# A change to a kernel

A Trainium2 kernel in raw Bass. Each change is traced through the code before it is run; then its result is given, and at the end why.

## The inputs

From the reference program:

~~~python
D_MODEL = 2048
BATCH = 1
SEQ = 256
DEPTH = 2
HEAD_DIM = 128
GRID_W = 64
BLOCK = 128
EPS = 1e-6
A_HEADS = 8
NA_ROWS = 8
NA_COLS = 16
B_Q_HEADS = 8
B_KV_HEADS = 2
AXIAL_THETA = 10000.0
C_Q_HEADS = 12
C_KV_HEADS = 4
C_WINDOW = 128
C_SIDE_BLOCKS = -(-C_WINDOW // BLOCK)
D_DILATIONS = ((128, 1), (512, 4), (2048, 16))
D_GROUPS = len(D_DILATIONS)
D_SLOTS = 4
D_Q_HEADS = D_GROUPS * D_SLOTS
ROPE_THETA = 500000.0
ROPE_DIMS = HEAD_DIM // 4
FFN_HIDDEN = ((-(-8 * D_MODEL // 3)) + 255) // 256 * 256
N_EVEN = (DEPTH + 1) // 2
N_ODD = DEPTH // 2
AB_IN = (3 * A_HEADS + B_Q_HEADS + 2 * B_KV_HEADS) * HEAD_DIM
AB_OUT = (A_HEADS + B_Q_HEADS) * HEAD_DIM
CD_IN = (C_Q_HEADS + 2 * C_KV_HEADS + D_Q_HEADS + 2 * D_SLOTS) * HEAD_DIM
CD_OUT = (C_Q_HEADS + D_SLOTS) * HEAD_DIM
kernel_name = "hybrid_natten_axial_window_dilated_encoder"
_drawn_inputs = setup_inputs
def setup_inputs(seed: int = 0) -> dict:
    key = jax.random.key(seed)
    ks = jax.random.split(key, 20)
    nrm = lambda k, shape, sc: jax.random.normal(k, shape, jnp.float32) * sc
    gain = lambda k, shape: 1.0 + 0.05 * jax.random.normal(k, shape, jnp.float32)
    return {
        "x": nrm(ks[0], (BATCH, SEQ, D_MODEL), 1.0),
        "attn_norm": gain(ks[1], (DEPTH, D_MODEL)),
        "ffn_norm": gain(ks[2], (DEPTH, D_MODEL)),
        "ab_w_in": nrm(ks[3], (N_EVEN, D_MODEL, AB_IN), D_MODEL ** -0.5),
        "ab_w_out": nrm(ks[4], (N_EVEN, AB_OUT, D_MODEL), AB_OUT ** -0.5),
        "a_q_norm": gain(ks[5], (N_EVEN, HEAD_DIM)),
        "a_k_norm": gain(ks[6], (N_EVEN, HEAD_DIM)),
        "a_rpb": nrm(ks[7], (N_EVEN, A_HEADS, 2 * NA_ROWS - 1, 2 * NA_COLS - 1), 0.5),
        "b_q_norm": gain(ks[8], (N_EVEN, HEAD_DIM)),
        "b_k_norm": gain(ks[9], (N_EVEN, HEAD_DIM)),
        "cd_w_in": nrm(ks[10], (N_ODD, D_MODEL, CD_IN), D_MODEL ** -0.5),
        "cd_w_out": nrm(ks[11], (N_ODD, CD_OUT, D_MODEL), CD_OUT ** -0.5),
        "c_q_norm": gain(ks[12], (N_ODD, HEAD_DIM)),
        "c_k_norm": gain(ks[13], (N_ODD, HEAD_DIM)),
        "c_sink": nrm(ks[14], (N_ODD, C_Q_HEADS), 0.5),
        "d_q_norm": gain(ks[15], (N_ODD, HEAD_DIM)),
        "d_k_norm": gain(ks[16], (N_ODD, HEAD_DIM)),
        "w_gate": nrm(ks[17], (DEPTH, D_MODEL, FFN_HIDDEN), D_MODEL ** -0.5),
        "w_up": nrm(ks[18], (DEPTH, D_MODEL, FFN_HIDDEN), D_MODEL ** -0.5),
        "w_down": nrm(ks[19], (DEPTH, FFN_HIDDEN, D_MODEL), FFN_HIDDEN ** -0.5),
    }
def setup_inputs(seed=0):
    import zlib
    import numpy as np
    out = dict(_drawn_inputs(seed))
    spreads = {}
    factors = {'attn_norm': 2.739,
     'a_q_norm': 5.45,
     'a_k_norm': 6.192,
     'b_q_norm': 8.0,
     'b_k_norm': 8.0,
     'c_q_norm': 8.0,
     'c_k_norm': 8.0,
     'c_sink': 8.0,
     'd_q_norm': 8.0,
     'd_k_norm': 8.0}
    for name, (base, spread) in spreads.items():
        noise = np.random.default_rng([zlib.crc32(name.encode()), seed]).standard_normal(out[name].shape)
        drawn = base * np.exp(spread * noise) if base else spread * noise
        out[name] = __import__('jax').numpy.asarray(drawn.astype(out[name].dtype))
    for name, factor in factors.items():
        out[name] = (out[name] * factor).astype(out[name].dtype)
    return out
~~~

## The kernel

This version passes the check below. Parts that the changes do not touch are left out, as marked.

~~~python
from contextlib import ExitStack
import concourse.bass as bass
from concourse import mybir
F32 = mybir.dt.float32
F32R = mybir.dt.float32r
BF16 = mybir.dt.bfloat16
ALU = mybir.AluOpType
ACT = mybir.ActivationFunctionType
AX = mybir.AxisListType
P = 128
SEQ = 256
TOK = SEQ // P
D_MODEL = 2048
FFN = 5632
DH = 128
N = 512
KC = D_MODEL // P
HC = FFN // P
XT = D_MODEL // N
HT = FFN // N
EPS = 1e-6
SCALE = DH ** -0.5
LOWEST = -2.0 ** 127
RING = 4
LEAD = RING - 1
UC = 2
KU = KC // UC
DOWN_UNITS = [(k, 2) for k in range(0, 20, 2)] + [(k, 1) for k in range(20, 24)] + [(k, 2) for k in range(24, HC, 2)]
DU = len(DOWN_UNITS)
assert DU % RING == 0 and KU % RING == 0 and sum(n for _, n in DOWN_UNITS) == HC
PAIRS = HC // 2
SEVEN = ((6, 9, 12, 15, 18), (3, 6, 9, 12, 15, 18))
SEVENS = [(d, p) for d in range(2) for p in SEVEN[d]]
PLAIN_END = 19
TWIN_UNITS = [(j, p) for p in range(PLAIN_END) for j in range(2)]
TWIN_UNITS += [(j, p) for j in range(2) for p in range(PLAIN_END, PAIRS)]
TU = len(TWIN_UNITS)
TWIN_END = [max(i for i, (tile, _) in enumerate(TWIN_UNITS) if tile == j) for j in range(2)]
SEVEN_END = 2 * SEVEN[0][-1] + 1
assert SEVEN[0][-1] == SEVEN[1][-1] and TU % RING == 0 and SEVEN_END + LEAD < TWIN_END[0] + LEAD
UP_PAIRS = KU
UP_PLAIN_END = 6
UP_UNITS = [(j, p) for p in range(UP_PLAIN_END) for j in range(2)]
UP_UNITS += [(j, p) for j in range(2) for p in range(UP_PLAIN_END, UP_PAIRS)]
UPU = len(UP_UNITS)
UP_END = [max(i for i, (tile, _) in enumerate(UP_UNITS) if tile == j) for j in range(2)]
UP_SEVEN = (2, 5)
UP_QUADS = len(UP_SEVEN)
# ... lines 49 to 55 stand in the diff
CD_TILES = [(8, "k_d", 0), (5, "q_d", 0), (6, "q_d", 4), (7, "q_d", 8), (3, "k_c", 0), (4, "v_c", 0),
            (0, "q_c", 0), (1, "q_c", 4), (2, "q_c", 8), (9, "v_d", 0)]
AB_MOVED = 12
AB_ITEMS = ([("b", h, 26 + 3 * h + (h == 1), None, 36 + 3 * h + (h == 1)) for h in range(8)]
            + [("a", h, t, None, t + 10) for h, t in enumerate((50, 53, 56, 59))]
            + [("a", h, t, t + 4, t + 6) for h, t in zip(range(4, 8), (72, 73, 74, 75))])
CD_ITEMS = ([("d", s, 43 + 4 * s, None, pv) for s, pv in enumerate((82, 83, 84, 87))]
            + [("c", h, t, t + 4, pv) for h, (t, pv) in enumerate(
                ((63, 69), (65, 71), (67, 73), (69, 75), (71, 77), (73, 79), (74, 80), (75, 81),
                 (79, 85), (81, 86), (82, 88), (83, 89)))])
AB_CHUNKS = list(range(8, 16)) + list(range(8))
CD_CHUNKS = list(range(8)) + list(range(12, 16)) + list(range(8, 12))
CHUNK_OF = {"a": 0, "b": 8, "c": 0, "d": 12}
OUT_UNITS = [(n, k) for half in range(2) for n in range(2) for k in range(4 * half, 4 * half + 4)]
OUT_UNITS += [(n, k) for n in range(2, XT) for k in range(KU)]
OUT_END = [max(i for i, (tile, _) in enumerate(OUT_UNITS) if tile == n) for n in range(XT)]
PAIR_UNITS = 2 * KU
class Mixer:
    def __init__(self, layer, tiles, items, chunks, fills, heads_before, qk_before, finished_before, last_users):
        self.tiles, self.items, self.chunks = tiles, items, chunks
        self.ticks = KU * len(tiles) + PAIR_UNITS
        self.head0 = heads_before
        self.qk0 = qk_before
        self.qk_tiles = [p for p, (_, kind, _) in enumerate(tiles) if kind[0] in "qk"]
        self.v_tiles = [p for p, (_, kind, _) in enumerate(tiles) if "v" in kind]
        self.fill = {}
        for t in range(self.ticks):
            for n, (_, _, _, at, _) in enumerate(items):
                if t == at:
                    self.fill["p", n] = fills
                    fills += 1
        self.fills = fills
        self.qk_rank = {p: q for q, p in enumerate(self.qk_tiles)}
        self.move0 = qk_before + (2 + HT) * layer
        self.scale_rank = {p: n for n, p in enumerate(p for p in self.qk_tiles if tiles[p][1] in ("q_a", "q_b", "q_c"))}
        self.finished = finished_before
        self.finish_rank = {}
        for p in self.qk_tiles:
            if tiles[p][1][0] == "q" or tiles[p][1] == "k_a":
                self.finish_rank[p] = finished_before + len(self.finish_rank)
        self.pv = sorted(range(len(items)), key=lambda n: (items[n][4], n))
        self.pv_rank = {n: r for r, n in enumerate(self.pv)}
        self.banks, self.bank_waits = [], []
        last = dict(last_users)
        for n, (kind, h, *_) in enumerate(items):
            late = n - len(items) + (4 if layer == 0 else 8)
            self.banks.append([0, 1] if kind == "d" else [n % 3] if late < 0 else [2 + late % 2 * 2])
            waits = {}
            for b in self.banks[n]:
                if b in last:
                    what, count = last[b]
                    waits[what] = max(waits.get(what, 0), count)
                last[b] = {"a": ("biased", h + 1), "b": ("exp_done", heads_before + n + 1)}.get(
                    kind, ("negmax_ready", heads_before + n + 1))
            self.bank_waits.append(waits)
        self.last_users = last
    def moved(self, n):
        return self.items[n][3] is None
    def write_tick(self, n):
        return self.exp_tick(n) + 1 + RING + LEAD + 2
    def exp_tick(self, n):
        kind, _, at, *_ = self.items[n]
        return at + 2
# ... lines 119 to 135 left out
    for layer, (tiles, items, chunks) in enumerate(((AB_TILES, AB_ITEMS, AB_CHUNKS), (CD_TILES, CD_ITEMS, CD_CHUNKS))):
# ... lines 137 to 158 left out
def encoder(nc, x, attn_gain, ffn_gain, ab_w_in, ab_w_out, a_gain, a_bias, b_gain, cd_w_in, cd_w_out,
            cd_gain, cd_gain_rot, sink, w_gate, w_up, w_down, ident, ident16, masks, axial, partial, out):
    ph, mixers, n_units = plan()
    with ExitStack() as ctx:
# ... lines 163 to 207 left out
        stages = sb("stages", [P, 4, TOK, N])
# ... lines 209 to 266 left out
        unit_used = sem("unit_used")
# ... lines 268 to 313 left out
        combined = sem("combined")
# ... lines 315 to 319 left out
        extra_ready = sem("extra_ready")
# ... lines 321 to 343 left out
        def up_combination(layer, i):
            return i + (layer * UP_TILES - UP_FIRST)
# ... lines 346 to 424 left out
        def _(sp):
# ... lines 426 to 468 left out
            def move_hidden(layer, i, v):
                if v == BLOCKS_AT:
# ... lines 471 to 473 left out
                if v == BACK_AT:
# ... lines 475 to 578 left out
        def _(pe):
# ... lines 580 to 681 left out
            for layer in range(2):
# ... lines 683 to 730 left out
                def up_tile(i, odd, twin, first=False):
                    for idx, (j, p) in enumerate(UP_UNITS):
# ... lines 733 to 735 left out
                        elif idx == 0:
                            pe.wait_ge(acc_free[0], i * TOK + TOK * (pu["a"] - 1))
                            pe.wait_ge(acc_free[1], i * TOK + TOK * (pu["b"] - 1))
                            if twin or isinstance(i, int):
                                done = up_combination(layer, i) if twin else up_combination(layer, UP_LAST + 1)
                                pe.wait_ge(combined, done + 1)
                        if twin and p in UP_SEVEN:
                            if j == 0:
                                q = UP_SEVEN.index(p)
# ... lines 745 to 766 left out
                def plain_unit(d, i, j, p):
                    if p == 0 and j == 0 and d:
                        pe.wait_ge(combined, 2 * UP_TILES + d + 1)
# ... lines 770 to 804 left out
        def _(act):
# ... lines 806 to 849 left out
                        ins = nc.scalar.activation(dst, src, ACT.Copy, scale=gain_of(gain, n * 4, c))
                    ins.then_inc(t_hi, 1)
            def store(n):
                dst = out.rearrange("(t p) n -> p t n", p=P)
                for tok in range(TOK):
                    act.wait_ge(added, TOK * n + tok + 1)
                    act.dma_start(dst[:, tok, n * N:n * N + N], stage[n % 2][:, tok, :]).then_inc(stored, 16)
            def split_lower(u, slot):
                act.wait_ge(w_loaded[slot], loads(u, slot))
                act.wait_ge(unit_used, u - RING + 1)
                nc.scalar.activation(w_hi[:, slot, 1, :], w_raw[:, slot, 1, :], ACT.Copy).then_inc(hi_ready, 1)
            def sums_hi(s, half, sums):
                raw, high, _ = sums
                act.wait_ge(seven_used, s + 1)
                act.wait_ge(t13_summed if half == 0 else t24_summed, s + 1)
                two = slice(2 * half, 2 * half + 2)
                nc.scalar.activation(high[:, two, :], raw[:, two, :], ACT.Copy).then_inc(th_ready, 1)
            def rows_hi(r, high, raw, s):
                if s is not None:
                    act.wait_ge(seven_used, s + 1)
                act.wait_ge(s_summed, r + 1)
                nc.scalar.activation(high, raw, ACT.Copy).then_inc(s_hi_ready, 1)
            def twin_tiles():
                for d in range(XT // 2):
                    for i, (j, p) in enumerate(TWIN_UNITS):
                        u = twin_unit(d, i)
                        if p in SEVEN[d] and j == 1:
                            split_lower(u, i % RING)
                        else:
                            split(u, i % RING)
                        if d == 0:
                            finish_up(1, HT - 1, False, False, i)
                        if p in SEVEN[d] and j == 0:
                            rows_hi(down_rows(d, p), s_hi[:], s_raw[:], down_sum(d, p))
                            for half in range(2):
                                sums_hi(down_sum(d, p), half, DOWN_T)
                        if i == SEVEN_END + LEAD:
                            act.wait_ge(seven_used, down_sum(d, SEVEN[d][-1]) + 2)
                            if d:
                                act.wait_ge(x_combined, d)
                            nc.scalar.activation(stage[2][:, 0, :], seven_bank(d, 0), ACT.Copy).then_inc(p1_copied, 1)
                        if d == 1 and i in (1, LEAD + 2):
                            store(0 if i == 1 else 1)
                store(2)
                store(3)
            def silu(layer, i, odd, twin):
                pu = ph["up", layer]
                if twin:
                    act.wait_ge(acc_free[0], i * 2 + (2 * pu["a"] + 2))
                for tok in range(TOK):
                    if not twin:
                        tok_done(0, tok, i + (pu["a"] + 1), up_unit(layer, i, UP_END[0] + 1))
                    src = stage[2][:, tok, :] if twin else bank_of(odd, 0, tok)
                    ins = nc.scalar.activation(stage[2][:, tok, :], src, ACT.Silu, scale=rstd[:, 2 * layer + 1, tok:tok + 1])
                    if not twin:
                        ins.then_inc(acc_free[0], 1)
                if twin:
                    ins.then_inc(silu_ready, 1)
            def hidden_hi(layer, i):
                act.wait_ge(landed, up_move(layer, i) * 64 + 64)
                for c in range(4):
                    dst = ht_hi[:, bass.ds(i * 4 + c, 1), :].rearrange("p c t -> p (c t)")
                    ins = nc.scalar.activation(dst.rearrange("p (t a i) -> p t a i", t=TOK, a=4), turned_chunk(c), ACT.Copy)
# ... lines 913 to 919 stand in the diff
                    silu(layer, i, odd, twin)
                if idx == SPLIT_AT - 1:
                    hidden_hi(layer, i)
            def up_tile(layer, i, odd, twin, before, first=False):
                for idx, (j, p) in enumerate(UP_UNITS):
                    u = up_unit(layer, i, idx)
                    if twin and p in UP_SEVEN and j == 1:
                        split_lower(u, idx % RING)
                    else:
                        split(u, idx % RING)
                    if first:
                        if idx == LEAD + 2:
                            residual_ssq(layer, "out", XT - 1)
                        if idx == LEAD + 3:
                            residual_hi(layer, "out", XT - 1)
                        if idx in (10, 12):
                            rows_hi(UP_QUADS * layer + (idx - 10) // 2, up_s_hi[:, (idx - 10) // 2], up_s_raw, None)
                    else:
                        finish_up(layer, i - 1, not odd, before, idx)
# ... lines 939 to 945 stand in the diff
            def evacuate(layer, p):
                m, pi = mixers[layer], ph["in", layer]
                _, kind, h0 = m.tiles[p]
                if p == 0 and layer:
                    act.wait_ge(rstd_ready, 2 * layer + 1)
                    act.wait_ge(x_stored, RES["out", layer] + 1)
                raw = stage[m.raw_stage(p)] if kind[0] in "qk" else None
                if kind[0] in "qk" and m.qk_rank[p] > 1:
                    act.wait_ge(blocks_ready, m.move0 + m.qk_rank[p] - 1)
                for tok in range(TOK):
                    tok_done(0, tok, pi["a"] + p + 1, pi["u"] + KU * (p + 1))
                    scale = rstd[:, 2 * layer, tok:tok + 1]
                    acc = ACC[0][:, tok, :]
                    if kind == "kv_b":
                        nc.scalar.activation(v_b[:, tok, :], acc[:, 2 * DH:], ACT.Copy)
                        nc.scalar.activation(raw[:, tok, 0:2 * DH], acc[:, 0:2 * DH], ACT.Copy).then_inc(acc_free[0], 1)
                    elif kind[0] == "v":
                        dst = {"v_a": v_a, "v_c": v_c, "v_d": v_d}[kind][:, tok, h0 * DH:h0 * DH + N]
                        nc.scalar.activation(dst, acc, ACT.Copy, scale=scale).then_inc(acc_free[0], 1)
                    else:
                        nc.scalar.activation(raw[:, tok, :], acc, ACT.Copy, scale=scale).then_inc(acc_free[0], 1)
            def scale_first():
                act.wait_ge(rstd_ready, 1)
                act.wait_ge(acc_free[0], TOK)
                act.wait_ge(x_stored, RES["out", 0] + 1)
                raw = stage[mixers[0].raw_stage(0)]
                for tok in range(TOK):
                    nc.scalar.activation(raw[:, tok, 0:2 * DH], raw[:, tok, 0:2 * DH], ACT.Copy,
                                         scale=rstd[:, 0, tok:tok + 1])
                    nc.scalar.activation(v_b[:, tok, :], v_b[:, tok, :], ACT.Copy,
                                         scale=rstd[:, 0, tok:tok + 1]).then_inc(kv_scaled, 1)
            def attention(layer, t):
                m = mixers[layer]
                for n in m.pv:
                    kind, h, _, _, at = m.items[n]
                    if t == at + 1:
                        r = m.pv_rank[n]
                        act.wait_ge(o_full, m.head0 + r + 1)
                        nc.scalar.activation(by_parity(ht_hi[:, CHUNK_OF[kind] + h, :], kind), o_view(kind),
                                             ACT.Copy).then_inc(ot_hi_ready, 1)
                for q, p in enumerate(m.qk_tiles):
                    _, kind, h0 = m.tiles[p]
                    cols = 2 * DH if kind == "kv_b" else N
                    if t == m.qk_tick(p, 0):
                        act.wait_ge(acc_free[0], 2 * (ph["in", layer]["a"] + p + 1))
                        if kind == "kv_b":
                            act.wait_ge(kv_scaled, 2)
                        if m.qk0 + q:
                            act.wait_ge(hssq_ready, TOK * (m.qk0 + q))
                            act.wait_ge(blocks_ready, m.move0 + q)
                        nc.scalar.activation(stage[1][:, :, 0:cols], stage[m.raw_stage(p)][:, :, 0:cols],
                                             ACT.Square).then_inc(sq_ready, 1)
                    if p in m.finish_rank and t == m.block_tick(p) + 6:
                        act.wait_ge(landed, 64 * (m.move0 + q + 1))
                        if kind == "q_d":
                            src = land_sb[:].rearrange("p a t c i -> p a (t c) i")
                            dst = query_tile(kind, h0).rearrange("p s c (t a i) -> p s (c t) a i", t=TOK, a=4)
                            for par in range(2):
                                ins = nc.scalar.activation(dst[:, par], src[:, :, :, par::2].rearrange("p a g i -> p g a i"),
                                                           ACT.Copy)
                            ins.then_inc(qk_ready, 1)
                            continue
                        if kind != "k_a":
# ... lines 1009 to 1143 left out
        def _(dve):
# ... lines 1145 to 1151 left out
                if tok == 0:
                    dve.wait_ge(acc_done[pair], uses)
                else:
                    dve.wait_ge(unit_used, units)
            def fill_to_xt(hi_count, bank, chunk, gain, gain_col):
                dve.wait_ge(t_hi, hi_count)
                for c in range(2):
                    hi = xt_hi[:, bass.ds(chunk + c, 1), :].rearrange("p c t -> p (c t)")
                    lo = xt_lo[:, bass.ds(chunk + c, 1), :].rearrange("p c t -> p (c t)")
                    ins = nc.vector.scalar_tensor_tensor(out=lo, in0=t_bank(bank)[:, c, :],
                                                         scalar=gain_x[:, gain, bass.ds(gain_col + c, 1)],
                                                         in1=hi.bitcast(F32), op0=ALU.mult, op1=ALU.subtract)
                ins.then_inc(t_read[bank], 1)
            def residual_add(layer, name, n):
                dve.wait_ge(x_stored, n + (RES[name, layer] + 1))
                dve.wait_ge(ssq_done, n + XT * LN_OF[name, layer])
                if name == "out" and isinstance(n, int) and 1 <= n <= 2:
                    dve.wait_ge(blocks_ready, mixers[layer].move0 + len(mixers[layer].qk_tiles) + n)
                pair, use = residual_use(layer, name, n)
                for tok in range(TOK):
                    tok_done(pair, tok, use + 1, residual_units(layer, name, n))
                    ins = nc.vector.tensor_tensor(stage[0][:, tok, :], ACC[pair][:, tok, :],
                                                  x_res[:, tok, bass.ds(n * N, N)], ALU.add)
                    ins.then_inc(acc_free[pair], 1)
            def turn(layer, name, n, q):
                if q == 0:
                    dve.wait_ge(t_hi, n * 2 + ph[name, layer]["th"])
                    wait_residual(dve, layer, name, n)
                    if name == "out":
                        dve.wait_ge(blocks_out, 16 * (mixers[layer].move0 + len(mixers[layer].qk_tiles) + 2))
                src = stage[0].rearrange("p t (c r j) -> p r c t j", c=4, r=4)
                dst = turn_sb[:].rearrange("p c (t q i) -> p q c t i", t=TOK, q=4)
                for r in range(4):
                    ins = nc.vector.transpose(dst[32 * r:32 * r + 32, q], src[32 * q:32 * q + 32, r])
                if q == 3:
                    ins.then_inc(turned, 1)
            def residual_blocks(layer, n):
                m = mixers[layer]
                wait_residual(dve, layer, "out", n)
                blocks(m.move0 + len(m.qk_tiles) + n, stage[0], 4)
            def residual_lo(layer, name, n):
                gain = GAIN_OF[LN_OF[name, layer]]
                if moved(name, n):
                    dve.wait_ge(landed, 64 * (mixers[layer].move0 + len(mixers[layer].qk_tiles) + n + 1))
                else:
                    dve.wait_ge(turned, turn_count(layer, name, n))
                for half in range(2):
                    dve.wait_ge(t_hi, n * 2 + (ph[name, layer]["th"] + half + 1))
                    for c in range(2 * half, 2 * half + 2):
                        hi = xt_hi[:, bass.ds(n * 4 + c, 1), :].rearrange("p c t -> p (c t)").bitcast(F32)
                        lo = xt_lo[:, bass.ds(n * 4 + c, 1), :].rearrange("p c t -> p (c t)")
                        parts = [(lo, turn_sb[:, c, :], hi)]
                        if moved(name, n):
                            hi, lo = (v.rearrange("p (t a i) -> p t a i", t=TOK, a=4) for v in (hi, lo))
                            parts = [(lo[:, tok], landed_chunk(c)[:, tok], hi[:, tok]) for tok in range(TOK)]
                        for part, src, high in parts:
                            ins = nc.vector.scalar_tensor_tensor(out=part, in0=src,
                                                                 scalar=gain_x[:, gain, bass.ds(n * 4 + c, 1)],
                                                                 in1=high, op0=ALU.mult, op1=ALU.subtract)
                    ins.then_inc(tile_split, 1)
            def mean_square(ln):
                dve.wait_ge(ssq_done, XT * (ln + 1))
                nc.vector.tensor_reduce(msq[:], ssq[:], AX.X, ALU.add).then_inc(msq_ready, 1)
            def gate_sums(layer, i, odd):
                pu = ph["up", layer]
                for tok in range(TOK):
                    tok_done(0, tok, i + (pu["a"] + 1), up_unit(layer, i, UP_END[0] + 1))
                    nc.vector.tensor_tensor(stage[2][:, tok, :], bank_of(odd, 0, tok), stage[2][:, tok, :],
                                            ALU.add).then_inc(acc_free[0], 1)
            def up_sums(layer, i, odd):
                pu = ph["up", layer]
                for tok in range(TOK):
                    tok_done(1, tok, i + (pu["b"] + 1), up_unit(layer, i, UP_END[1] + 1))
                    nc.vector.tensor_tensor(stage[3][:, tok, :], bank_of(odd, 1, tok), stage[3][:, tok, :],
                                            ALU.add).then_inc(acc_free[1], 1)
            def hidden(layer, i, odd, twin):
                pu = ph["up", layer]
                if twin:
                    dve.wait_ge(silu_ready, up_combination(layer, i) + 1)
                    dve.wait_ge(acc_free[1], i * 2 + (2 * pu["b"] + 2))
                else:
                    dve.wait_ge(acc_free[0], i * 2 + (2 * pu["a"] + 2))
                for tok in range(TOK):
                    if not twin:
                        tok_done(1, tok, i + (pu["b"] + 1), up_unit(layer, i, UP_END[1] + 1))
                    ins = nc.vector.scalar_tensor_tensor(out=stage[2][:, tok, :],
                                                         in0=stage[3][:, tok, :] if twin else bank_of(odd, 1, tok),
                                                         scalar=rstd[:, 2 * layer + 1, tok:tok + 1],
                                                         in1=stage[2][:, tok, :], op0=ALU.mult, op1=ALU.mult)
                    if not twin:
                        ins.then_inc(acc_free[1], 1)
                if twin:
                    ins.then_inc(hidden_ready, 1)
                    dve.wait_ge(hidden_ready, up_combination(layer, i) + 1)
                else:
                    dve.wait_ge(acc_free[1], i * 2 + (2 * pu["b"] + 2))
                if not (isinstance(i, int) and i == 0):
                    dve.wait_ge(tile_split, i * 2 + (split_count(layer, "up", 0) - 1))
                blocks(up_move(layer, i), stage[2], 4)
            def hidden_lo(layer, i):
                dve.wait_ge(landed, up_move(layer, i) * 64 + 64)
                for c in range(4):
                    if c % 2 == 0:
                        dve.wait_ge(t_hi, i * 2 + (ph["up", layer]["th"] + c // 2 + 1))
                    hi, lo = (t[:, bass.ds(i * 4 + c, 1), :].rearrange("p c t -> p (c t)").rearrange(
                        "p (t a i) -> p t a i", t=TOK, a=4) for t in (ht_hi, ht_lo))
                    ins = nc.vector.tensor_tensor(lo, turned_chunk(c), hi.bitcast(F32), ALU.subtract)
# ... lines 1259 to 1269 stand in the diff
            def up_combine(layer, i, odd):
                c = up_combination(layer, i)
                dve.wait_ge(seven_used, up_sum(layer, i, UP_QUADS - 1) + 2)
                dve.wait_ge(blocks_ready, up_move(layer, i - 1) + 1)
                dve.wait_ge(p1_copied, c + 1)
                nc.vector.tensor_tensor(up_total, only_bank(odd, 2), stage[2][:, 0, :], ALU.add).then_inc(total_ready, 1)
                dve.wait_ge(total_ready, c + 1)
                nc.vector.tensor_tensor(stage[3][:, 0, :], only_bank(odd, 1), up_total, ALU.add)
                nc.vector.tensor_tensor(stage[2][:, 1, :], only_bank(odd, 3), up_total, ALU.add).then_inc(extra_ready, 1)
                dve.wait_ge(extra_ready, c + 1)
                nc.vector.tensor_tensor(stage[3][:, 1, :], only_bank(odd, 1), stage[2][:, 1, :],
                                        ALU.add).then_inc(combined, 1)
            def rotate_axial(which, n0, n1, n2):
                nh = n0.shape[2]
                cos = axial_sb[:, 2 * which].unsqueeze(2).broadcast_to([P, TOK, nh, DH])
                nc.vector.tensor_tensor(n1, n2, cos, ALU.mult)
                for tok in range(TOK):
                    for s in range(2):
                        pair = "p h (a s j) -> p h a s j"
                        dst = n0[:, tok].rearrange(pair, a=2, s=2)[:, :, :, s, :]
                        src = n2[:, tok].rearrange(pair, a=2, s=2)[:, :, :, 1 - s, :]
                        sin = axial_sb[:, 2 * which + 1, tok].rearrange("p (a s j) -> p a s j", a=2, s=2)[:, :, s, :]
                        ins = nc.vector.tensor_tensor(dst, src, sin.unsqueeze(1).broadcast_to([P, nh, 2, DH // 4]),
                                                      ALU.mult)
                step.then(ins)
                step.then(nc.vector.tensor_tensor(n0, n0, n1, ALU.add))
            def rotate_partial(which, dst, n1, n0, n2):
                cos = partial_sb[:, which, 0].unsqueeze(2).broadcast_to([P, TOK, 4, 32])
                nc.vector.tensor_tensor(n1, n2, cos, ALU.mult)
                for s in range(2):
                    sin = partial_sb[:, which, 1, :, 16 * s:16 * s + 16].unsqueeze(2).broadcast_to([P, TOK, 4, 16])
                    ins = nc.vector.tensor_tensor(n0[:, :, :, 16 * s:16 * s + 16], n2[:, :, :, 16 - 16 * s:32 - 16 * s],
                                                  sin, ALU.mult)
                step.then(ins)
                step.then(nc.vector.tensor_tensor(dst, n0, n1, ALU.add))
            def blocks(move, src, nh, by_head=False):
                if not isinstance(move, int) or move:
                    dve.wait_ge(blocks_out, move * 16)
                if nh == 2:
                    for tok in range(TOK):
                        dst = turn_sb[:, :, 64 * tok:64 * tok + 64].rearrange("p b (c i) -> p c b i", c=2)
                        ins = nc.vector.transpose(dst, src[:, tok, 0:2 * DH].rearrange("p (c b j) -> p c b j", c=2, b=4))
                elif by_head:
                    for tok in range(TOK):
                        dst = turn_sb[:].rearrange("p b (c t i) -> p t c b i", c=4, t=TOK)[:, tok]
                        ins = nc.vector.transpose(dst, src[:, tok].rearrange("p (c b j) -> p c b j", c=4, b=4))
                else:
                    dst = turn_sb[:].rearrange("p b (g i) -> p g b i", g=TOK * 4)
                    ins = nc.vector.transpose(dst, src[:].rearrange("p t (c b j) -> p (t c) b j", c=4, b=4))
                ins.then_inc(blocks_ready, 1)
            def head_squares(layer, q, nh):
                dve.wait_ge(sq_ready, mixers[layer].qk0 + q + 1)
                if mixers[layer].qk0 + q:
                    dve.wait_ge(hrstd_ready, TOK * (mixers[layer].qk0 + q))
                for tok in range(TOK):
                    nc.vector.tensor_reduce(head_ssq[:, tok:tok + 1, 0:nh], heads_of(stage[1], nh)[:, tok:tok + 1], AX.X,
                                            ALU.add).then_inc(hssq_ready, 1)
            def scale_heads(layer, q, dst, src):
                nh = dst.shape[2]
                for tok in range(TOK):
                    dve.wait_ge(hrstd_ready, TOK * (mixers[layer].qk0 + q) + tok + 1)
                    r = head_rstd[:, tok, 0:nh].unsqueeze(2).broadcast_to([P, nh, DH])
# ... lines 1332 to 1489 left out
                                                  ALU.add))
                a11, a12, a21, a22 = (a_of[:, c, tok * P:tok * P + P] for tok in range(TOK) for c in range(UC))
                nc.vector.tensor_tensor(s_of[:, 2, :], a21, a11, ALU.subtract)
                step.then(nc.vector.tensor_tensor(s_of[:, 0, :], a21, a22, ALU.add))
                step.then(nc.vector.tensor_tensor(s_of[:, 1, :], s_of[:, 0, :], a11, ALU.subtract))
                nc.vector.tensor_tensor(s_of[:, 3, :], a12, s_of[:, 1, :], ALU.subtract).then_inc(s_summed, 1)
            def row_lows(r, raw, high, low):
                dve.wait_ge(s_hi_ready, r + 1)
                nc.vector.tensor_tensor(low, raw, high.bitcast(F32), ALU.subtract).then_inc(s_ready, 1)
            def loads(u, slot):
                if isinstance(u, int):
                    return 16 * (u // RING + 1)
                return u * (16 // RING) + 16 - (16 // RING) * slot
            def weight_sums(u, a, s, sums):
                b = (a + 1) % RING
                raw = sums[0]
                dve.wait_ge(w_loaded[a], loads(u, a))
                dve.wait_ge(w_loaded[b], loads(u + 1, b))
                dve.wait_ge(tl_ready, s * 2 + 2)
                b12, b22 = w_raw[:, b, 0, :], w_raw[:, b, 1, :]
                nc.vector.tensor_tensor(raw[:, 0, :], b12, w_raw[:, a, 0, :], ALU.subtract)
                nc.vector.tensor_tensor(raw[:, 1, :], b12, b22, ALU.subtract).then_inc(t13_summed, 1)
                dve.wait_ge(t13_summed, s + 1)
                nc.vector.tensor_tensor(raw[:, 2, :], b22, raw[:, 0, :], ALU.subtract).then_inc(t2_summed, 1)
                dve.wait_ge(t2_summed, s + 1)
                nc.vector.tensor_tensor(raw[:, 3, :], w_raw[:, a, 1, :], raw[:, 2, :], ALU.subtract).then_inc(t24_summed, 1)
                dve.wait_ge(t24_summed, s + 1)
            def sum_lows(s, sums):
                raw, high, low = sums
                for half in range(2):
                    dve.wait_ge(th_ready, s * 2 + (half + 1))
                    two = slice(2 * half, 2 * half + 2)
                    nc.vector.tensor_tensor(low[:, two, :], raw[:, two, :], high[:, two, :].bitcast(F32),
                                            ALU.subtract).then_inc(tl_ready, 1)
            def split_lower(u, b):
                dve.wait_ge(hi_ready, u + 1)
                nc.vector.tensor_tensor(w_lo[:, b, 1, :], w_raw[:, b, 1, :], w_hi[:, b, 1, :].bitcast(F32),
                                        ALU.subtract).then_inc(lo_ready, 1)
            def up_tile(layer, i, odd, twin, before, first=False):
                for idx, (j, p) in enumerate(UP_UNITS):
                    u = up_unit(layer, i, idx)
                    if first and idx == LEAD - 1:
                        residual_add(layer, "out", XT - 1)
                    if not first:
                        finish_up(layer, i - 1, not odd, before, idx)
                    if twin and p in UP_SEVEN and j == 1:
                        sum_lows(up_sum(layer, i, UP_SEVEN.index(p)), UP_T)
                        split_lower(u, idx % RING)
                    else:
                        split(u, idx % RING)
                    if first:
                        if LEAD - 1 <= idx < LEAD + 3:
                            turn(layer, "out", XT - 1, idx - LEAD + 1)
                        if idx == LEAD + 3:
                            residual_lo(layer, "out", XT - 1)
                            mean_square(2 * layer + 1)
                        if idx in (10, 12):
                            r = (idx - 10) // 2
                            row_lows(UP_QUADS * layer + r, up_s_raw, up_s_hi[:, r], up_s_lo[:, r])
                        if idx in (8, 10):
                            r = (idx - 8) // 2
                            row_sums(UP_QUADS * layer + r, UP_SEVEN[r], (xt_hi, xt_lo), up_a_raw, up_s_raw)
                    if twin and j == 1 and p + 1 in UP_SEVEN:
# ... lines 1553 to 1559 stand in the diff
                    return slice((2 * d + j) * N, (2 * d + j) * N + N)
                dve.wait_ge(seven_used, down_sum(d, SEVEN[d][-1]) + 2)
                dve.wait_ge(x_stored, RES["down", 1] + 1)
                dve.wait_ge(p1_copied, 2 * UP_TILES + d + 1)
                nc.vector.tensor_tensor(x_res[:, 0, cols(0)], stage[2][:, 0, :], x_res[:, 0, cols(0)], ALU.add)
                step.then(nc.vector.tensor_tensor(stage[2][:, 1, :], seven_bank(d, 2), stage[2][:, 0, :], ALU.add))
                nc.vector.tensor_tensor(stage[3][:, 0, :], seven_bank(d, 1), stage[2][:, 1, :], ALU.add)
                step.then(nc.vector.tensor_tensor(stage[3][:, 1, :], seven_bank(d, 3), stage[2][:, 1, :], ALU.add))
                nc.vector.tensor_tensor(stage[2][:, 0, :], seven_bank(d, 1), stage[3][:, 1, :],
                                        ALU.add).then_inc(combined, 1)
                nc.vector.tensor_tensor(x_res[:, 0, cols(1)], stage[3][:, 0, :], x_res[:, 0, cols(1)], ALU.add)
                nc.vector.tensor_tensor(x_res[:, 1, cols(0)], stage[3][:, 1, :], x_res[:, 1, cols(0)], ALU.add)
                dve.wait_ge(combined, 2 * UP_TILES + d + 2)
                nc.vector.tensor_tensor(x_res[:, 1, cols(1)], stage[2][:, 0, :], x_res[:, 1, cols(1)],
                                        ALU.add).then_inc(x_combined, 1)
            def output_add(n):
                d, j = n // 2, n % 2
                dve.wait_ge(x_combined, d + 1)
                if d:
                    dve.wait_ge(stored, 3 * 16 * TOK)
                for tok in range(TOK):
                    tok_done(0, tok, ph["down", 1]["a"] + n + 1, twin_unit(d, TWIN_END[j]) + 1)
                    nc.vector.tensor_tensor(stage[j][:, tok, :], plain_bank(d, j, tok), x_res[:, tok, n * N:n * N + N],
                                            ALU.add).then_inc(added, 1)
            def twin_tiles():
                for d in range(XT // 2):
                    for i, (j, p) in enumerate(TWIN_UNITS):
                        if d == 0:
                            finish_up(1, HT - 1, False, False, i)
                        if d == 1 and i == LEAD - 1:
                            output_add(1)
                        u = twin_unit(d, i)
                        if p not in SEVEN[d] or j == 0:
                            split(u, i % RING)
                        if p in SEVEN[d] and j == 0:
                            row_lows(down_rows(d, p), s_raw[:], s_hi[:], s_lo[:])
                            sum_lows(down_sum(d, p), DOWN_T)
                        if p in SEVEN[d] and j == 1:
                            split_lower(u, i % RING)
                        if p + 1 in SEVEN[d]:
                            if j == 0:
                                row_sums(down_rows(d, p + 1), p + 1, (ht_hi, ht_lo), a_raw[:], s_raw[:])
                            else:
                                weight_sums(u + 1, (i + 1) % RING, down_sum(d, p + 1), DOWN_T)
                        if i == SEVEN_END + LEAD:
                            combine(d)
                    output_add(2 * d)
                output_add(XT - 1)
            for layer in range(2):
                m, pi, po, pu, pd = mixers[layer], *(ph[s, layer] for s in ("in", "out", "up", "down"))
                for p in range(len(m.tiles)):
                    for k in range(KU):
                        if layer == 1 and p == 0 and k == LEAD - 1:
                            residual_add(0, "down", XT - 1)
                        if layer == 0 and p == 0 and k == 0:
                            input_lo(0)
                        if layer == 0 and p == 0 and k == 0:
                            dve.wait_ge(half_hi, 1)
                            nc.vector.tensor_tensor(w_lo[:, 0, 0, :], w_raw[:, 0, 0, :], w_hi[:, 0, 0, :].bitcast(F32),
                                                    ALU.subtract).then_inc(half_lo, 1)
                            input_lo(1)
                            dve.wait_ge(hi_ready, 1)
                            nc.vector.tensor_tensor(w_lo[:, 0, 1, :], w_raw[:, 0, 1, :], w_hi[:, 0, 1, :].bitcast(F32),
# ... lines 1623 to 1690 left out
        def _(pool):
# ... lines 1692 to 1696 left out
            nc.gpsimd.sem_inc(combined, 1)
# ... lines 1698 to 1801 left out
~~~

## The check

Each version is built for the chip and then run in the instruction-level simulator with its race detector on. The run must end, and the outputs must be finite and agree with the reference within bounds. A version can fail by a data race, a semaphore race, a deadlock, NaN or inf, wrong values, a read of memory that it has not written, or a refusal by the build. The simulator fills memory that was never written with NaN and refuses most reads of bytes that still belong to an earlier tile.

## Change 1, to the kernel above

~~~diff
--- before.py
+++ after.py
@@ -49,7 +49,9 @@
 UP_FIRST, UP_LAST = 1, HT - 3
 UP_TILES = UP_LAST - UP_FIRST + 1
 UP_SUMS = 2 * UP_TILES * UP_QUADS
-BLOCKS_AT, BACK_AT, SPLIT_AT = 9, 11, 12
+GATE_AT, SILU_AT, UP_AT, HIDDEN_AT = 1, 3, 4, 6
+BLOCKS_AT, BACK_AT, SPLIT_AT = 11, 14, 15
+COMBINE_AT = 2 * UP_SEVEN[-1] + 1 + RING
 assert UP_TILES % 2 == 0
 AB_TILES = [(8, "kv_b", 0), (6, "q_b", 0), (7, "q_b", 4), (0, "q_a", 0), (2, "k_a", 0), (4, "v_a", 0),
             (1, "q_a", 4), (3, "k_a", 4), (5, "v_a", 4)]
@@ -913,7 +915,7 @@
                     if c % 2:
                         ins.then_inc(t_hi, 1)
             def finish_up(layer, i, odd, twin, idx):
-                if idx == (2 if twin else 1):
+                if idx == (SILU_AT if twin else 1):
                     if isinstance(i, int) and i == 0:
                         act.wait_ge(rstd_ready, 2 * layer + 2)
                         act.wait_ge(x_stored, RES["down", layer] + 1)
@@ -939,7 +941,7 @@
                     if twin and p in UP_SEVEN and j == 0:
                         for half in range(2):
                             sums_hi(up_sum(layer, i, UP_SEVEN.index(p)), half, UP_T)
-                    if twin and idx == 2 * UP_SEVEN[-1] + 1 + LEAD:
+                    if twin and idx == COMBINE_AT:
                         act.wait_ge(seven_used, up_sum(layer, i, UP_QUADS - 1) + 2)
                         act.wait_ge(blocks_ready, up_move(layer, i - 1) + 1)
                         nc.scalar.activation(stage[2][:, 0, :], only_bank(odd, 0), ACT.Copy).then_inc(p1_copied, 1)
@@ -1259,11 +1261,11 @@
                     if c % 2:
                         ins.then_inc(tile_split, 1)
             def finish_up(layer, i, odd, twin, idx):
-                if twin and idx == 0:
+                if twin and idx == GATE_AT:
                     gate_sums(layer, i, odd)
-                if twin and idx == 2:
+                if twin and idx == UP_AT:
                     up_sums(layer, i, odd)
-                if idx == 3:
+                if idx == (HIDDEN_AT if twin else 3):
                     hidden(layer, i, odd, twin)
                 if idx == SPLIT_AT:
                     hidden_lo(layer, i)
@@ -1553,7 +1555,7 @@
                         if isinstance(i, int) and i == UP_FIRST:
                             dve.wait_ge(x_stored, RES["down", layer] + 1)
                         weight_sums(u + 1, (idx + 1) % RING, up_sum(layer, i, UP_SEVEN.index(p + 1)), UP_T)
-                    if twin and idx == 2 * UP_SEVEN[-1] + 1 + LEAD:
+                    if twin and idx == COMBINE_AT:
                         up_combine(layer, i, odd)
             def combine(d):
                 def cols(j):
~~~

### Trace

1. The hunks, in order.
 - Constants: `BLOCKS_AT, BACK_AT, SPLIT_AT` go from 9, 11, 12 to 11, 14, 15. New names are `GATE_AT, SILU_AT, UP_AT, HIDDEN_AT = 1, 3, 4, 6` and `COMBINE_AT`.
 - ScalarE `finish_up`: the twin silu moves from unit 2 to 3 (`stage[2]`, `acc_free[0]`, `silu_ready`).
 - ScalarE `up_tile`: the copy of `only_bank(odd, 0)` into `stage[2][:, 0]` moves to `COMBINE_AT` (`p1_copied`).
 - VectorE `finish_up`: `gate_sums` 0 to 1, `up_sums` 2 to 4, twin `hidden` 3 to 6 (`stage[2]`, `stage[3]`, `acc_free`, `blocks_ready`).
 - VectorE `up_tile`: `up_combine` moves to `COMBINE_AT` (`combined`, `total_ready`, `extra_ready`).

2. Numbers. `UP_UNITS` has p 0..5 interleaved (idx 0..11), then j=0 p=6,7 (idx 12, 13), then j=1 p=6,7 (idx 14, 15). `UPU` is 16 and `UP_END` is [13, 15]. `UP_SEVEN = (2, 5)` puts the quads at idx 4/5 and 10/11. `COMBINE_AT = 2*5+1+4 = 15`, formerly 14. Is any new position outside the loop? The largest is 15, the last unit, so every branch still fires once per tile. `UP_SEVEN` is defined just above the new lines, so `COMBINE_AT` resolves.

3. Tails. The last up tile (10) is finished inside the next phase. In `twin_tiles`, `finish_up(1, HT - 1, False, False, i)` sees i up to 43, so 14 and 15 fire. Tile 10 fills hidden chunks 40..43, which are pairs 20 and 21. Those come after `PLAIN_END` 19, hence at i of 40 or more, later than 15. `DOWN_UNITS` has 10+4+10 = 24 entries and chunk 40 is entry 22, also later than 15. The layer-0 call itself is left out. `row_sums` reads p up to 18, chunks 36 and 37, which belong to tile 9 and are finished at idx 15 of tile 10. No early reader results.

4. ScalarE against VectorE in one steady twin tile i, previous tile also twin. ScalarE runs split, then `finish_up`, then `sums_hi`, then the copy. VectorE runs `finish_up`, then split or `sum_lows`, then `weight_sums`, then combine.
 - idx 1, VectorE: `gate_sums` waits for tile i-1's accumulators through `tok_done` and increments `acc_free[0]` twice.
 - idx 3, ScalarE: silu waits `acc_free[0], i * 2 + (2 * pu["a"] + 2)`, which those two increments meet.
 - idx 3, VectorE: `weight_sums` for units 4 and 5, then ScalarE idx 4 `sums_hi`, then VectorE idx 5 `sum_lows` on `th_ready`.
 - idx 4, VectorE: `up_sums` needs tile i-1 only.
 - idx 6, VectorE: `hidden` waits `silu_ready` (ScalarE idx 3) and `acc_free[1]` (VectorE idx 4).
 Can this cycle? ScalarE idx 3 needs VectorE idx 1, and VectorE idx 6 needs ScalarE idx 3 and 4. Every edge points to an earlier or equal unit, so no cycle.

5. TensorE against `up_sums`. Does the later `up_sums` starve the quad at idx 4? TensorE's idx 0 waits for `acc_free` of tile i-2 (`TOK * (pu["a"] - 1)`) and for `combined`. The quad's waits are in lines 745 to 766, left out. If they ask for tile i-1's frees, VectorE supplies them at idx 1 and 4. Before idx 4 VectorE needs ring slots freed by units up to idx -1 of this tile and loads of units 4 and 5; none needs the quad. TensorE can therefore wait without a cycle.
 Could the quad write banks that `up_sums` still reads? The banks swap by `odd`; the products whose lows come from idx 4 or 5 follow `up_sums` on VectorE's queue. A start before that would rest on the unprinted waits, which count frees rather than positions; the printed lines show no conflict.

6. Combination at idx 15. `seven_used` for the last quad comes from TensorE idx 10, whose quad takes unit 11 too. ScalarE's split of unit 15 needs unit 11 consumed (`u - RING + 1`), so the new position adds no wait on later work. TensorE's idx 12..15 need only splits that precede the combine on VectorE. The next tile's TensorE idx 0 waits `combined`, incremented at the end of VectorE idx 15, before anything in the next tile. No cycle.

7. `stage[2]` reuse. The copy of tile i overwrites what `blocks` of tile i-1 read. Both engines wait `blocks_ready, up_move(layer, i - 1) + 1`; that increment now comes at VectorE idx 6, well before 15. `stage[3]` is read by `hidden`, which waits for its own `hidden_ready` before `blocks`, so the same count covers it.
 After the last twin tile 8, the non-twin silu of tile 9 writes `stage[2]` without a `blocks_ready` wait. ScalarE ran `hidden_hi` of tile 8 at idx 14 of tile 9, and its `landed` wait follows the blocks of tile 8. That closes the overwrite.

8. Same-engine reads. The Trainium skill's Vector engine page warns that a following read needs a semaphore even on one engine. `stage[2][:, 1]` is covered by `extra_ready`, which VectorE waits. `stage[3][:, 1]` carries `combined`, which `up_sums` does not wait for directly. Now `weight_sums` at idx 3 stands between, with VectorE's own waits on `t13_summed`, `t2_summed` and `t24_summed`; when those later increments arrive, the strict FIFO engine is past the earlier write. The delay therefore strengthens this edge. In tile 9, which is not twin, `weight_sums` is absent, but several splits and the `gate_sums` instructions lie between, more than before the change.

9. The DMA trip. VectorE blocks at idx 6 (twin) or 3; the sync engine's part runs at v = 11 and 14; ScalarE reads at 14 and VectorE at 15. The exact body and call of `move_hidden` are left out. If v counts loads, reaching v = 11 needs consumption of about unit 7, past 6. If it counts something later, `BACK_AT` and `SPLIT_AT` keep the old distances: back to ScalarE read 11/11 becomes 14/14, back to VectorE 11/12 becomes 14/15. The read waits `landed`, so lateness cannot yield stale data.

10. Reuse of the turned and landed bytes. `blocks` waits `blocks_out` for earlier moves. `hidden` waits `tile_split` of the previous tile, whose `hidden_lo` ran at idx 15 of the preceding trip, before this idx 6. `hidden_lo` waits `t_hi`, so ScalarE's reads are done as well. At idx 15 VectorE runs `hidden_lo` in `finish_up` and `up_combine` afterwards, the same order as the old 12 then 14, so an alias of `up_total` with those bytes would see no inversion.

11. Mixed neighbours. Tile 1 finishes tile 0 with `before` false: silu at 1, `hidden` at 3, no sums. Tile 9 finishes tile 8 as twin on both engines with the same flag, so positions 1, 3, 4, 6 pair up. The semaphores' counts are unchanged; only positions move, and each incrementer is the same engine as before.

12. Weighing. No new operand, buffer or count appears. The riskiest access is the silu and `hidden` pair on `stage[2]`, closed by `acc_free[0]` and `dve.wait_ge(silu_ready, up_combination(layer, i) + 1)`. The remaining doubt is the unprinted `move_hidden` call and quad waits. The forecast is a pass.

Verdict before the run: it passes the check (chance of passing: 88 in 100).

### Result

The version failed with a data race.

~~~text
RaceCondition: Single-core race (core 0)
READ(stages) without proper synchronization with prior op WRITE(stages) which is DVE instruction #730, but this READ is only synchronized with DVE instructions through #729.
Prior Instruction I-14948 : DVE TensorTensor wait:S[extra_ready]>=R[DVE_tmp_14725] out=[dt.float32@stages_set+3584:[[4096, 128], [1, 512]]] in=[dt.float32@psum_set+512:[[4096, 128], [1, 512]], dt.float32@stages_set+2560:[[4096, 128], [1, 512]]] op=AluOpType.add  update:S[combined]++1
Current Instruction I-14966 : DVE TensorTensor wait:S[unit_used]>=248 out=[dt.float32@stages_set+3584:[[4096, 128], [1, 512]]] in=[dt.float32@psum_set+3584:[[4096, 128], [1, 512]], dt.float32@stages_set+3584:[[4096, 128], [1, 512]]] op=AluOpType.add  update:S[acc1_free]++1
~~~

## Trying a fix

The message has VectorE's in-place add of `up_sums` read `stages` at 3584, `stage[3][:, 1]`, while ordered only through #729; #730 is the last add of `up_combine`, which increments `combined`. Layer 0's up units start at 72 + 32 = 104, so `unit_used` 248 = 104 + 9 * 16 is the end of tile 8, finished in tile 9. At unit 14 the combine preceded VectorE's unit-15 split, so TensorE's unit 15, and with it `unit_used`, followed the write. `COMBINE_AT` = 15 puts the combine behind that split. Tile 9 is not twin and has no `weight_sums`; step 8 took the instructions between for order. A repair needs a completion wait: `up_sums`, the reader, can take it and keep the position. The reads of `gate_sums` are covered by `extra_ready` and `p1_copied`.

~~~diff
--- before.py
+++ after.py
@@ -1222,4 +1222,5 @@
                                             ALU.add).then_inc(acc_free[0], 1)
             def up_sums(layer, i, odd):
+                dve.wait_ge(combined, up_combination(layer, i) + 2)
                 pu = ph["up", layer]
                 for tok in range(TOK):
~~~

GpSimd's single increment makes `combined` equal c + 2 once combination c is done, the count `combine` also uses, so the new wait covers the write of `stage[3][:, 1]` in both layers. It waits for an earlier instruction of the same queue, so no cycle arises, and later increments follow it. The count and the expression's form in the loop are new risks, both small. A second fault in the unprinted `move_hidden` call, hidden by the early stop, weighs more. Chance of passing: 86 in 100.

The patched version passed the check.

The run confirms that the `combined` wait in `up_sums` clears the race and that the check reports no second fault behind it; the patched version was not run on a chip. The wait truly orders the read and keeps every new position. Between twin tiles it repeats order that `weight_sums` supplies. The end of `up_combine` could take it too. The start at 104 and the unit-15 link rest on left-out lines (`plan()`, `split`).

## Why change 1 failed

The checker's rule for this pair is that the read needs a semaphore path that covers the write, or an explicit drain; later instructions on the same queue alone supply neither. In the passing kernel that path likely ran through the split of unit 15 and TensorE's count (`split` is left out).

On a chip, the Trainium skill's Vector engine page says one intervening DVE op removed the measured stale read. Several stand here, so likely only the checker objects (not run).

The trace in hindsight. Step 8 went wrong. It found the exact pair, "`stage[3][:, 1]` carries `combined`, which `up_sums` does not wait for directly", and even that tile 9 lacks `weight_sums`. It then closed the edge because "several splits and the `gate_sums` instructions lie between". That treats queue distance as synchronization; the checker follows semaphores.

It also did not ask what had ordered the pair before. Step 6 wrote that units 12 to 15 "need only splits that precede the combine", which shows that the path through unit 15 no longer covers the combine, but used it only against deadlock.

If `split`, which is left out, waits as `split_lower` does, the first split in tile 9 tied to a `combined`-gated TensorE unit is idx 4's, and `finish_up` runs `up_sums` before it. "Strengthens this edge" therefore holds only between twin tiles. Step 12 wrongly called the silu and `hidden` pair on `stage[2]` the riskiest access; the waits it names order that pair, not the one that raced. Step 3 also has a wrong number: `TWIN_UNITS` first reaches pair 20 at i = 39, not at 40 or more. That is still later than 15, so its conclusion stands.

To carry over. When a write moves past an instruction whose semaphore had ordered it before a later access, trace a new semaphore path from that write to the access, on the same engine too, including at the last trip where a helper's waits vanish. Intervening VectorE instructions alone, without a wait that covers the write or an explicit drain, do not satisfy this race detector.
